# A change to a kernel

A Trainium2 kernel in raw Bass. Each change is traced through the code before it is run; then its result is given, and at the end why.

## The inputs

From the reference program:

~~~python
D_MODEL = 1024
BATCH = 1
SEQ = 256
DEPTH = 2
N_MIXERS = 2
N_Q_HEADS = 8
N_KV_HEADS = 2
HEAD_DIM = D_MODEL // N_Q_HEADS
Q_PER_KV = N_Q_HEADS // N_KV_HEADS
ROT_DIM = HEAD_DIM // 4
ROPE_THETA = 500000.0
WINDOW = 128
BLOCK = 128
D_RNN = 3 * D_MODEL // 2
N_RNN_BLOCKS = 16
RNN_BLOCK_W = D_RNN // N_RNN_BLOCKS
CONV_W = 4
CONV_LEFT = 2
LRU_C = 8.0
D_FF = 4 * D_MODEL
DN_ALPHA = (2.0 * DEPTH) ** 0.25
DN_BETA = (8.0 * DEPTH) ** -0.25
LN_EPS = 1e-5
ADA_INIT = 0.5
N_ATTN_LAYERS = (DEPTH + N_MIXERS - 1) // N_MIXERS
N_RNN_LAYERS = DEPTH // N_MIXERS
DEPTH_2 = 1
GRID_W = 64
CTX_LEN = 256
D_HY = D_MODEL // 4
D_HG = D_MODEL // 2
D_FN = D_MODEL // 4
D_MIX = D_HY + D_HG + D_FN
HY_ORDER = 2
HY_SHORT_CONV = 3
HY_BANDS = 16
HY_EMB_DIM = 1 + 2 * HY_BANDS
HY_FILTER_HIDDEN = 64
HY_DECAY_TARGET = 1e-2
HY_FAST_DECAY_PCT = 0.3
HY_SLOW_DECAY_PCT = 1.5
D_HY_PROJ = (HY_ORDER + 1) * D_HY
HG_HEAD_DIM = 128
HG_HEADS = D_HG // HG_HEAD_DIM
HG_CHUNK = 64
FN_GROUPS = 4
def setup_inputs(seed=0):
    out = dict(first_inputs(seed))
    for name, value in second_inputs(seed + 1).items():
        if name != "x":
            out[name + "_2"] = value
    return out
def setup_inputs(seed=0):
    import zlib
    import numpy as np
    out = dict(_drawn_inputs(seed))
    spreads = {}
    factors = {'attn_sinks': 8.0,
     'rnn_conv_b': 3.234,
     'rnn_b_a': 31.35,
     'rnn_b_x': 27.615,
     'ctx_2': 25.58,
     'c_ctx_2': 8.0,
     'hy_conv_b_2': 4.297,
     'hy_filt_b1_2': 2.976,
     'hy_filt_b2_2': 2.761,
     'hy_bias_2': 2.977,
     'hg_norm_g_2': 2.816,
     'fn_b_2': 8.0,
     'fn_norm_g_2': 2.697,
     'hy_filt_freq_2': 2.799,
     'hy_norm_g_2': 4.267}
    for name, (base, spread) in spreads.items():
        noise = np.random.default_rng([zlib.crc32(name.encode()), seed]).standard_normal(out[name].shape)
        drawn = base * np.exp(spread * noise) if base else spread * noise
        out[name] = __import__('jax').numpy.asarray(drawn.astype(out[name].dtype))
    for name, factor in factors.items():
        out[name] = (out[name] * factor).astype(out[name].dtype)
    return out
~~~

## The kernel

This version passes the check below. Parts that the changes do not touch are left out, as marked.

~~~python
import collections
import math
import numpy as np
import concourse.bass as bass
from concourse import mybir
F32 = mybir.dt.float32
F32R = mybir.dt.float32r
U32 = mybir.dt.uint32
I32 = mybir.dt.int32
ALU = mybir.AluOpType
ACT = mybir.ActivationFunctionType
AX = mybir.AxisListType.X
D, S, P = 1024, 256, 128
KT = D // P
WIN = 128
BW = 96
NT, NGR, QUAD = 12, 4, 32
TILES = [(g, i) for g in range(NGR) for i in range(3)]
NE = 16
DEPTH = 2
ALPHA = (2.0 * DEPTH) ** 0.25
LN_EPS, RMS_EPS = 1e-5, 1e-6
CH = 2048
HALF = CH // 2
RING = 6
SLOTS = 4
N_CHUNKS = 278
N_STATIC = 364
NG = 4
CAP = 640
def _cols(spec):
    at, out = 0, {}
    for name, n in spec:
        out[name] = (at, at + n)
        at += n
    return out, at
PCOL, PN = _cols([("ada_b", 96), ("ada_b2", 48), ("ln_g", 32), ("ln_b", 32), ("n1g", 8), ("n2g", 8),
                  ("fing", 8), ("hycw", 18), ("hycb", 6), ("hybias", 4), ("hyg", 2), ("lb", 8),
                  ("hgg", 4), ("fnb", 2), ("fng", 2), ("sinks", 8), ("rb", 16), ("rw", 128),
                  ("fnw", 256), ("eps5", 1), ("eps6", 1)])
RCOL, RN = _cols([("cw", 4 * NT), ("cb", NT), ("ba", 2 * NT), ("bx", 2 * NT), ("lam", 2 * NT)])
FCOL, FN = _cols([("w1", 64), ("w2", 64), ("w3", 1024), ("b1", 1), ("b2", 1), ("fr", 1)])
TCOL, TN = _cols([("ropec", 256), ("ropes", 256), ("roper", 32), ("amask", 512)])
T2COL, T2N = _cols([("dc", 512), ("ds", 512), ("ic", 512), ("is", 512), ("flc", 512), ("fls", 512),
                    ("fcc", 128), ("fcs", 128), ("lmask", 1024), ("iota", 16), ("zf", 256), ("decf", 512), ("decb", 512)])
W_QKV, W_ATT, W_MLP0, W_RNN, W_MLP1, W_IN2, W_OUT2, W_MOE, W_END = 0, 12, 20, 84, 120, 184, 212, 220, 412
W_Q, W_V, W_FZ, W_ZP, W_G = (W_IN2 + n for n in (8, 12, 16, 18, 24))
RNN_SEQ = [("z", t, j) for t in range(NT) for j in range(2)] + [("o", t, 0) for t in range(NT)]
RNN_AT = {key: W_RNN + n for n, key in enumerate(RNN_SEQ)}
A2_TURNS = ((0,), (1,), (2,), (3,), (4,), (5,), (), ())
A2_ORDER = [8, 9, 10, 11, 12, 13, 14, 6, 15, 16, 7, 17] + list(range(6)) + list(range(18, 24))
RNN_CHUNKS = {("z", t): 2 if t < 8 else 1 for t in range(2, NT)} | {("o", t): 1 for t in (0, 1, 2, 3, 5, 6, 9, 10)}
ADA_ORDER = [0, 4, 1, 5, 2, 6, 3, 7] + list(range(8, 48))
ADA_COL = [2 * j for j in ADA_ORDER] + [96 + 2 * j for j in A2_ORDER]
E_PIECES = [0, 1, 8, 16, 17, 18, 19]
# ... lines 56 to 65 stand in the diff
    MOE_SEQ += [(q, kind, n) for q, kind in ((_p + 1, "g"), (_p, "d"), (_p + 1, "u")) if q < 16 for n in range(4)]
MOE_AT = {key: W_MOE + n for n, key in enumerate(MOE_SEQ)}
EXPERTS = ((0, 0), (1, 0), (1, 1), (1, 2), (0, 1), (1, 3), (2, 0), (2, 1), (0, 2), (2, 2), (2, 3), (3, 0), (0, 3), (3, 1), (3, 2), (3, 3))
SCATTERS = {7: 1, 12: 2, 14: 0}
SCATTER_ORDER = (1, 2, 0, 3)
Y_SUMS, Y_LOW = {4: 2, 8: 6, 12: 10}, {1: 4, 2: 8, 0: 12, 3: 14}
XG_BANKS = ((4, 6), (5, 7), (2, 3), (4, 6))
MCOL, MN = _cols([("tri", 128), ("slot", CAP), ("mine", 5)])
SQ_LN, SQ_CTX, SQ_POS, SQ_FN, SQ_HY, SQ_MOE, SQ_END = (0, 8, 12, 16), 4, 20, 24, 25, 26, 30
def stream_order():
    mlp = "ww" + "wawaww" * 8
    pieces = lambda chunks: "".join(2 * c for c in chunks)
    order = "eeaa" + "aawaaww" + "eawaaww" + "aawaaww" + "www" + pieces("ee" + "a" * 6 + "wa" * 4 + mlp)
    for t in range(2, NT):
        order += "ww" + "aa" * RNN_CHUNKS.get(("z", t), 0)
    for t in range(NT):
        order += "w" + "aa" * RNN_CHUNKS.get(("o", t), 0)
    mlp = "ww" + "".join("w" + "a" * (len(turn) > 0) + "w" + "a" * (len(turn) > 1) + "ww" for turn in A2_TURNS)
    order += pieces(mlp + "aaw" * 2 + "aa" + "w" * 10 + "w" * 4 + "w" * 96)
    assert len(order) == 2 * N_CHUNKS
    out, n = [], {"w": 0, "a": 0, "e": 0}
    for kind in order:
        out.append((kind, n[kind]))
        n[kind] += 1
    assert n["w"] == W_END
    return out
STREAM = stream_order()
W_AT = [c for c, (kind, _) in enumerate(STREAM) if kind == "w"]
ADA_AT = [c for c, (kind, _) in enumerate(STREAM) if kind != "w"]
WHOLE = [W_ATT <= w < W_MLP0 or W_RNN <= w < W_MLP1 for w in range(W_END)]
SPLIT = [w for w in range(W_END) if not WHOLE[w]]
def x_splits(n):
    return 4 * (n - (n > MOD_LN1))
def split_upto(w):
    return w - sum(WHOLE[:w])
X_MOE = 40
NEXT_X = ((0,), (1,), (2,), (3,), (4, 5), (6, 7), (), (), (0, 1, 2), (3, 4, 5), (6, 7), (), (), (), (), ())
def tiles_of(p):
    return group_tiles(EXPERTS[p][0])
def group_tiles(i):
    return (0, 1) if i == 0 else (i + 1,)
def tiles_upto(p):
    return sum(len(tiles_of(q)) for q in range(p + 1))
Sems = collections.namedtuple("Sems", """
    x_pos in_rnn in_c in_c8 in_par in_x in_att in_c2 in_gw in_late in_filt in_sel out
    w_high w_low used ada ada_pe mod_set x_alpha
    act dve
    lam_abs lam_exp silu_c8 silu_c silu_c2 ones
    t2 x_high x_low x_whole x_add x_scaled x_next sums
    qk_mm qk_out rope_mm rope_ps qk v_out score_mm sc smax exp prob pt_mm pt pv_mm ot
    mean_mm xc sq var_mm root
    relu relu2 h_high h_low
    xp gt xcv xb gate_mm gate_ps gates tl scan gelu y_gated
    f_sig lb kp upd ato sin_mm sin_arg sin filt_mm hs kf_mm kf v_val kc kct_mm kct st_mm st
    q_sig q_out zp g_sig g_out fz conv_done
    level_mm picked out_q out_mm out_sq out_copy gated sum_mm out_rt o_diag out_root mix_high mix_low
    hy_tr vt2 dft_mm dft inv_mm yv mixed fa_mm fa fl_mm fy fn_mm
    rlogit rmax rexp go cnt order onehot diag comb_w cw_mm cw db_mm scat xt_mm xt xg_mm xg_high xg_low
    silu h ht_mm e_high e_low y_out y_add sc_mm final
""")
class Mem:
    def __init__(self, nc):
        self.nc = nc
        self.total = 53208
        self.base = (nc.sbuf_base + 31) // 32 * 32
        self.at = 0
        view, rounded, place = self.view, self.rounded, self.place
        PS = self.PS = nc.alloc_psum_tensor("ps", [P, 8, 512], F32)
        kt = lambda ap, n=KT: ap.rearrange("p (k t) -> p k t", k=n)
        self.kt = kt
        self.ring = view("ring", place(RING * HALF), RING * HALF)
        self.WH = rounded("w_high", place(SLOTS * HALF), SLOTS * HALF)
        aWL = place(SLOTS * HALF)
        self.WL = rounded("w_low", aWL, SLOTS * HALF)
        self.X = kt(view("x", place(2048), 2048))
        aT1, aT2, aC = place(2048), place(2048), place(2048)
        self.T1, self.T2 = kt(view("t_one", aT1, 2048)), kt(view("t_two", aT2, 2048))
        self.CB = view("cond", aC, 2048).rearrange("p (a n) -> p a n", a=2)
        self.MOD = view("mod", place(160), 160)
        self.PAR = view("par", place(PN), PN)
# ... lines 146 to 183 left out
        RM = view("rnn_misc", aM + 128, 7 * 2 * NT)
        self.cs, self.hba, self.hbx, self.cs2, *self.lam_t = (RM[:, 2 * NT * n:2 * NT * (n + 1)] for n in range(7))
        aG = aB + 10256
        self.GW = view("gw", aG, NT * 4 * P + NGR * 4 * BW)
        self.GWO = self.GW[:, 0:NT * 4 * P].rearrange("p (t o n) -> p t o n", t=NT, o=4)
        self.GWB = self.GW[0:BW, NT * 4 * P:].rearrange("p (g o n) -> p g o n", g=NGR, o=4)
        assert aG + NT * 4 * P + NGR * 4 * BW <= self.total
        pbt = lambda n, a, k: view(n, a, 256 * k).rearrange("p (b t) -> p b t", b=k)
        pgidt = lambda n, a: view(n, a, 3072).rearrange("p (g i d t) -> p g i d t", g=2, i=3, d=2)
        self.GT, self.Y = pbt("gt", aB, NT), pbt("y", aT1, NT)
        self.TA, self.AA, self.TI = pgidt("ta", aB + 3072), pgidt("aa", aB + 6144), pgidt("ti", aX + 2048)
        self.HSC = view("hsc", aXL + 1024, 1536).rearrange("p (i d t) -> p i d t", i=3, d=2)
        self.XCV = pbt("xcv", aWL, 9)
        self.XP = view("xp", aWL + 2304, 780).rearrange("p (a t) -> p a t", a=3)
        self.XB3 = view("xb_three", aWL + 3084, 512, BW).rearrange("p (g t) -> p g t", g=2)
# ... lines 199 to 335 left out
def tensor_program(nc, m, s, arrived):
    pe, PS = nc.tensor, m.PS
    def mm(out, stationary, moving, start, stop):
        return pe.matmul(out, stationary, moving, start=start, stop=stop, skip_group_check=True)
# ... lines 340 to 347 left out
    def out_tile(w, out, src, order=range(KT), fresh=True):
        pe.wait_ge(s.w_low, split_upto(w + 1))
        for k in order:
            ins = mm3(out, weight(w, k * P), pair(src, slice(None), k), k == order[0] and fresh, k == order[-1])
# ... lines 352 to 370 left out
    def heads(p, part, tiles):
# ... lines 372 to 374 left out
        for tile in tiles:
            for k in range(2):
                lo = k * 512 + (tile - 4 * "ABC".index(part)) * P
                ins = mm3(PS[:, tile // 2, (tile % 2) * 256:(tile % 2 + 1) * 256], weight(w, lo), pair(XIN, slice(None), 2 * p + k),
# ... lines 379 to 382 left out
    def values(p):
        w = QKV_AT[p, "C"]
        for b in range(2):
            for k in range(2):
                ins = mm3(PS[:, 5, b * 256:(b + 1) * 256], pair(XIN, slice(None), 2 * p + k, slice(b * P, (b + 1) * P)), weight(w, k * 512 + 256, 256),
# ... lines 388 to 464 left out
    weighted(0)
    scores(3)
    weighted(1)
    for j in range(2, 4):
        ada_piece(E_PIECES[3 + j], PS[:, 2, j:j + 1])
    attend(2)
    attend(3)
    weighted(2)
    weighted(3)
    pe.wait_ge(s.ot, 4)
    for n in range(KT):
        piece = whole(W_ATT + n)
        for k in range(KT):
            ins = mm(PS[:, 4 + n // 2, (n % 2) * 256:(n % 2 + 1) * 256], piece[:, k * P:(k + 1) * P], m.OT[:, k, :], k == 0, k == KT - 1)
        ins.then_inc(s.used, 1)
    def layer_norm(r):
        for k in range(KT):
            pe.wait_ge(s.x_add, 8 * r + k + 1)
            ins = mm(m.MEAN, m.ONES, m.X[:, k, :], k == 0, k == KT - 1)
        ins.then_inc(s.mean_mm, 1)
        for k in range(KT):
            if k % 2 == 0:
                pe.wait_ge(s.sq, SQ_LN[r] + k // 2 + 1)
            ins = mm(m.VAR, m.ONES, m.T2[:, k, :], k == 0, k == KT - 1)
        ins.then_inc(s.var_mm, 1)
    def square_sums(sq0, var, sq, n):
        for k in range(n):
            if k % 2 == 0:
                pe.wait_ge(s.sq, sq0 + k // 2 + 1)
            ins = mm(var, m.ONES, sq[:, k, :], k == 0, k == n - 1)
        ins.then_inc(s.var_mm, 1)
    def first_tiles(w0, x_low):
        for p in range(4):
            pe.wait_ge(s.x_low, x_low + p)
            for n in range(3):
                if p == 0:
                    pe.wait_ge(s.w_low, split_upto(w0 + n + 1))
                for k in (2 * p, 2 * p + 1):
                    ins = mm3(PS[:, n // 2, (n % 2) * 256:(n % 2 + 1) * 256], weight(w0 + n, k * P), pair(XIN, slice(None), k), k == 0 and n != 1, k == KT - 1)
                if p == 3:
                    ins.then_inc(s.used, 1)
    def mlp(w0, t0, turns, x_low):
        for i in range(turns):
            t = t0 + i
            if i == 0 and x_low is not None:
                if t >= 1:
                    pe.wait_ge(s.relu, 2 * t)
                first_tiles(w0, x_low)
            for a in range(2):
                if t >= 1:
                    pe.wait_ge(s.relu, 2 * t + a - 1)
                for j in range(2):
                    if i > 0 or x_low is None or (a, j) == (1, 1):
                        first = not (i == 0 and x_low is not None)
                        out_tile(w0 + 8 * i + 2 * a + j, PS[:, a, j * 256:(j + 1) * 256], XIN, fresh=first)
            for a in range(2):
                pe.wait_ge(s.h_low, 2 * t + a + 1)
                for j in range(2):
                    second_product(w0 + 8 * i + 4 + 2 * a + j, pair(m.H1, slice(None), a, slice(j * 256, (j + 1) * 256)), t % 8 == 0 and a == 0 and j == 0,
                                   t % 8 == 7 and a == 1 and j == 1)
    layer_norm(0)
    mlp(W_MLP0, 0, 8, x_splits(MOD_LN0) + 1)
    layer_norm(1)
    square_sums(SQ_CTX, PS[:, 7, 0:256], m.CTX_SQ, KT)
    def z_half(t, j):
        if t >= 2 and j == 0:
            pe.wait_ge(s.gt, t - 1)
        piece = whole(RNN_AT["z", t, j])
        for k in range(KT):
            ins = mm(PS[:, t % 2, j * 256:(j + 1) * 256], piece[:, k * P:(k + 1) * P], m.XF[:, k, :], k == 0, k == KT - 1)
        ins.then_inc(s.used, 1)
    def first_z():
        pieces = [whole(RNN_AT["z", 0, j]) for j in range(2)]
        for k in range(KT):
            if k % 2 == 0:
                pe.wait_ge(s.x_whole, k // 2 + 1)
            for j in range(2):
                ins = mm(PS[:, 0, j * 256:(j + 1) * 256], pieces[j][:, k * P:(k + 1) * P], m.XF[:, k, :], k == 0 and j == 0, k == KT - 1)
                if k == KT - 1:
                    ins.then_inc(s.used, 1)
# ... lines 545 to 566 stand in the diff
        for k in range(KT):
            if t == NT - 1 and k in (2, 4, 6):
                ins.then_inc(s.sums, 1)
            ins = mm(PS[:, 4 + k // 2, (k % 2) * 256:(k % 2 + 1) * 256], piece[:, k * P:(k + 1) * P], m.Y[:, t, :], t == 0 and k % 2 == 0, False)
        ins.then_inc(s.used, 1)
    first_z()
    z_of(1)
# ... lines 574 to 591 stand in the diff
    mlp(W_MLP1, 8, 8, x_splits(MOD_LN2) + 1)
    layer_norm(3)
    square_sums(SQ_POS, m.VAR, m.T2, KT)
    filt = lambda n: m.fp(n)
    def filters(step):
        if step == 0:
            pe.wait_ge(s.in_filt, 16)
            pe.wait_ge(s.in_late, 48)
            mm(PS[0:64, 4, 0:256], filt("w1")[0:33, :], m.tab("zf", 33), True, True).then_inc(s.sin_mm, 1)
        elif step == 1:
            pe.wait_ge(s.sin, 1)
            mm(PS[0:64, 5, 0:256], filt("w2"), m.h1, True, True).then_inc(s.sin_mm, 1)
        elif step < 6:
            o, b = (step - 2) // 2, (step - 2) % 2
            pe.wait_ge(s.sin, 2)
            mm(PS[:, 4 + 2 * o + b, :], m.h2[:, b * P:(b + 1) * P], filt("w3")[:, o * 512:(o + 1) * 512], True, True).then_inc(s.filt_mm, 1)
        else:
            o = step - 6
            pe.wait_ge(s.hs, 4)
            for r, (tb, src) in enumerate((("dc", m.HS), ("ds", m.HD))):
                for f in range(2):
                    for b in range(2):
                        ins = mm(PS[:, 4 + 2 * o + r, f * 256:(f + 1) * 256], m.tab(tb)[:, b * 256 + f * P:b * 256 + (f + 1) * P], src[:, o, b, :], b == 0, b == 1)
                ins.then_inc(s.kf_mm, 1)
    filters_after = {1: (0,), 2: (1,), 3: (2,), 4: (3,), 5: (4, 5), 6: (6, 7)}
    for p in range(4):
        pe.wait_ge(s.x_low, x_splits(MOD_POS) + p + 1)
        for t in range(2):
            if p == 0:
                pe.wait_ge(s.w_low, split_upto(W_IN2 + t + 1))
            for k in (2 * p, 2 * p + 1):
                ins = mm3(PS[:, t, :].rearrange("p (s t) -> p s t", s=2), weight(W_IN2 + t, k * P), (m.XH[:, :, k, :], m.XL[:, :, k, :]), k == 0, k == KT - 1)
            if p == 3:
                ins.then_inc(s.used, 1)
    filters(0)
    for t in range(2, 8):
        bank = t % 4
        w = W_IN2 + t
        if t >= 4:
            pe.wait_ge(s.f_sig, t - 3)
        pe.wait_ge(s.w_low, split_upto(w + 1))
        for k in range(KT):
            ins = mm3(PS[:, bank, :].rearrange("p (s t) -> p s t", s=2), weight(w, k * P), (m.XH[:, :, k, :], m.XL[:, :, k, :]), k == 0, k == KT - 1)
        ins.then_inc(s.used, 1)
        for step in filters_after.get(t, ()):
            filters(step)
    def in_tiles(w, bank):
        for j in range(2):
            out_tile(w + j, PS[:, bank, j * 256:(j + 1) * 256], XIN)
    def values_of(half):
        w = W_V + half
        pe.wait_ge(s.w_low, split_upto(w + 1))
        for b in range(4):
            if half == 0:
                pe.wait_ge(s.f_sig, 5 + b)
            for k in range(2):
                kk = 2 * half + k
                x = tuple(t[:, b // 2, kk, (b % 2) * P:(b % 2 + 1) * P] for t in (m.XH, m.XL))
                ins = mm3(PS[:, b, :], x, weight(w, k * 512, 512), kk == 0, kk == KT - 1)
        ins.then_inc(s.used, 1)
    def level(lev):
        if lev == 0:
            pe.wait_ge(s.q_out, 2)
        else:
            pe.wait_ge(s.picked, lev)
            pe.wait_ge(s.upd, lev)
        if lev < 8:
            pe.wait_ge(s.kp, lev + 1)
        for h in range(4):
            for b in range(2):
                q_at, k_at = h * S + b * P, h * S + (b if lev < 8 else 1 - b) * P
                kp = m.KP[:, k_at:k_at + P] if lev < 8 else m.block(m.aKSF, m.aKPB, P, k_at, P)
                qp = m.block(m.aQSB, m.aQPF, 1 << (lev - 1), q_at, P) if lev else m.Q[:, q_at:q_at + P]
                ins = mm(PS[:, 4 + h // 2, ((h % 2) * 2 + b) * P:((h % 2) * 2 + b + 1) * P], kp, qp, True, True)
        ins.then_inc(s.level_mm, 1)
    def context_turned():
        pe.wait_ge(s.kc, 1)
        pe.wait_ge(s.v_val, 4)
        for n in range(16):
            ins = pe.transpose(PS[:, n // 4, (n % 4) * P:(n % 4 + 1) * P], m.Fg[:, 1, n // 2, (n % 2) * P:(n % 2 + 1) * P], m.ident)
# ... lines 672 to 747 left out
    def mixed_out(blocks):
        for k in blocks:
            pe.wait_ge(s.mix_low, MIX_AT[k])
            for n in range(4):
                w = W_OUT2 + n
                pe.wait_ge(s.w_low, split_upto(w + 1))
                ins = mm3(PS[:, n // 2, (n % 2) * 256:(n % 2 + 1) * 256], weight(w, k * P), pair(m.MXS, slice(None), k), k == 6 and n % 2 == 0, k == 5)
# ... lines 755 to 827 left out
    for r in range(4):
# ... lines 829 to 831 left out
        for part in range(2):
            for j in range(2):
                ins = tokens(PS[:, XG_BANKS[r][part], j * 256:(j + 1) * 256], part, 2 * r + j, slice(0, 256))
# ... lines 835 to 847 left out
    def other_tokens():
        pe.wait_ge(s.scat, 5)
        pe.wait_ge(s.cw, 1)
        for k in range(KT):
            pe.wait_ge(s.xg_high, 4 + max(k - 1, 0))
            tokens(PS[:, 4 + k % 2, 0:CAP - 256], 0, k, slice(256, CAP)).then_inc(s.xg_mm, 1)
            pe.wait_ge(s.xg_low, 4 + max(k - 1, 0))
            tokens(PS[:, 6 + k % 2, 0:CAP - 256], 1, k, slice(256, CAP)).then_inc(s.xg_mm, 1)
    def hidden(p, kind, n):
        w = MOE_AT[p, kind, n]
        pe.wait_ge(s.w_low, split_upto(w + 1))
        for a, tile in enumerate(tiles_of(p)):
            for k in (2 * n, 2 * n + 1):
# ... lines 861 to 866 left out
                slots = slice(tile * P, (tile + 1) * P)
# ... lines 868 to 892 left out
    def down(p):
# ... lines 894 to 896 left out
        for n in range(4):
            w = MOE_AT[p, "d", n]
            pe.wait_ge(s.w_low, split_upto(w + 1))
            for a in range(len(tiles_of(p))):
                if n == 0:
                    pe.wait_ge(s.e_low, tiles_upto(p - 1) + a + 1)
                for half in range(2):
# ... lines 904 to 907 left out
                    ins = mm3(PS[:, bank, :], pair(m.HB, slice(None), a, n), weight(w, half * 512, 512), start, stop)
            ins.then_inc(s.used, 1)
    def scatter(i, r):
# ... lines 911 to 914 left out
        for d in (2 * r, 2 * r + 1):
            out, blk = PS[:, 6 + r % 2, (d % 2) * 256:(d % 2 + 1) * 256], slice(d * P, (d + 1) * P)
# ... lines 917 to 940 left out
def scalar_program(nc, m, s, arrived, cvec, ccol, par, rpar, xT, tab, ident_d, gw, ctxT, posT, tab2, fpar, moe_tab):
    act, PS = nc.scalar, m.PS
    op = Order(act, s.act)
    split = [0]
    def A(out, in_, func, inc=None, **k):
        op(act.activation, out, in_, func, inc=inc, **k)
# ... lines 947 to 967 left out
    def first_x(p):
        act.wait_ge(s.mod_set, p + 1)
        act.wait_ge(s.in_x, 16)
        for k in (2 * p, 2 * p + 1):
            A(m.T2[:, k, :], m.X[:, k, :], ACT.Identity, s.t2 if k % 2 else None, scale=m.combo[:, k:k + 1], bias=m.MOD[:, k:k + 1], apart=True)
        A(m.XH[:, 0, 2 * p:2 * p + 2, :], m.T2[:, 2 * p:2 * p + 2, :], ACT.Copy, s.x_high)
    def shifted(n, shift):
        for k in range(KT):
            if k % 2 == 0:
                act.wait_ge(s.t2, 4 * n + k // 2 + 1)
            if n == MOD_LN1:
                A(m.XF[:, k, :], m.T2[:, k, :], ACT.Identity, s.x_whole if k % 2 else None, bias=shift[:, k:k + 1], apart=True)
            else:
                A(m.XH[:, 0, k, :], m.T2[:, k, :], ACT.Identity, s.x_high if k % 2 else None, bias=shift[:, k:k + 1], apart=True)
    def next_x(n, blocks):
        for k in blocks:
            act.wait_ge(s.x_scaled, 8 * n + k + 1)
            A(m.X[:, k, :], m.T1[:, k, :], ACT.Identity, s.x_next, bias=m.combo[:, 16 + k:17 + k], apart=True)
# ... lines 986 to 990 left out
    def root(n, dst, src, scale, eps):
        act.wait_ge(s.var_mm, n)
        A(dst, src, ACT.Sqrt, s.root, scale=scale, bias=m.par(eps))
# ... lines 994 to 1008 left out
            act.wait_ge(s.used, QKV_AT[3, "C"] + 1)
            A(m.VT, PS[:, 5, :].rearrange("p (b n) -> p b n", b=2), ACT.Copy, s.v_out, apart=True)
    act.dma_start(m.RPAR, rpar).then_inc(s.in_rnn, 16)
    act.dma_start(m.CB[:, 1, :], cvec[1:2, :].broadcast_to([P, D])).then_inc(s.in_c2, 16)
    act.dma_start(m.COND[2], cvec[2:3, :].broadcast_to([P, D])).then_inc(s.in_c2, 16)
    batches = ((0, 0), (0, 1), (1, 0), (1, 1))
    def scores(n):
        a = n % 2
        sm = m.SM[:, 32 * n:32 * n + 32]
        act.wait_ge(s.smax, n + 1)
        A(sm[:, 12:16], sm[:, 4:8], ACT.Exp)
        for h in range(4):
            A(m.SC[:, a, h, :], m.SC[:, a, h, :], ACT.Exp, s.exp if h == 3 else None, bias=sm[:, 8 + h:9 + h], accum_out=sm[:, 16 + h:17 + h], apart=h > 0)
    def attend(n):
        act.wait_ge(s.pt_mm, n + 1)
        A(m.PT[:, n % 2, :, :, :], PS[:, 6:8, :].rearrange("p b (h k q) -> p (b h) k q", h=2, k=2), ACT.Copy, s.pt, apart=True)
    def weighted(n):
        g, b = batches[n]
        act.wait_ge(s.pv_mm, n + 1)
        A(m.OT[:, 4 * g:4 * g + 4, b * P:(b + 1) * P], PS[:, (0, 1, 3, 0)[n], :].rearrange("p (h q) -> p h q", h=4), ACT.Copy, s.ot, apart=True)
    scores(0)
    scores(1)
    act.wait_ge(s.lam_abs, 1)
    A(m.lam_t[1], m.lam_t[1], ACT.Exp, s.lam_exp)
    attend(0)
    attend(1)
    scores(2)
    weighted(0)
    weighted(1)
    scores(3)
    attend(2)
    attend(3)
    weighted(2)
    weighted(3)
    for h in range(2):
        A(m.X[:, 4 * h:4 * h + 4, :], m.X[:, 4 * h:4 * h + 4, :], ACT.Copy, s.x_alpha, scale=ALPHA, apart=h > 0)
    act.wait_ge(s.in_c2, 32)
    A(m.CB[:, 1, :], m.CB[:, 1, :], ACT.Silu, s.silu_c2)
    A(m.COND[2], m.COND[2], ACT.Silu, s.silu_c2)
    high_upto(W_MLP0 + 4)
    def mlp(w0, t0, turns):
        for i in range(turns):
            t, w = t0 + i, w0 + 8 * i
            high_upto(w + 5)
            if t % 8 > 0:
                next_x(2 * (t // 8), NEXT_X[t - 1])
            for a in range(2):
                act.wait_ge(s.used, w + 2 * a + 2)
                if t >= 1:
                    act.wait_ge(s.relu2, 2 * t + a - 1)
                A(m.R1[:, a, :], PS[:, a, :], ACT.Relu, s.relu, apart=True)
                act.wait_ge(s.relu2, 2 * t + a + 1)
                A(m.H1[0][:, a, :], m.R2[:, a, :], ACT.Copy, s.h_high, apart=True)
                high_upto(w + 7)
            high_upto(w + 12)
    layer_norm(0)
    root(1, m.RSTD, m.VAR, 1.0 / D, "eps5")
    shifted(MOD_LN0, m.combo[:, 32:40])
    act.dma_start(m.CTX0, ctxT).then_inc(s.in_c2, 16)
    act.dma_start(m.GW, gw).then_inc(s.in_gw, 16)
    mlp(W_MLP0, 0, 3)
    act.wait_ge(s.in_c2, 48)
    for i in range(4):
        A(m.CTX_SQ[:, 2 * i:2 * i + 2, :], m.CTX0[:, 2 * i:2 * i + 2, :], ACT.Square, s.sq, apart=True)
        mlp(W_MLP0 + 8 * (3 + i), 3 + i, 1)
    mlp(W_MLP0 + 56, 7, 1)
    layer_norm(1)
    root(2, m.RSTD, m.VAR, 1.0 / D, "eps5")
    shifted(MOD_LN1, m.combo[:, 32:40])
    root(3, m.RSTD_CTX, PS[:, 7, 0:256], 1.0 / D, "eps6")
    next_x(1, range(8))
    def z_of(t):
        act.wait_ge(s.used, RNN_AT["z", t, 1] + 1)
        if t >= 3:
            act.wait_ge(s.xcv, t - 2)
        else:
            act.wait_ge(s.xp, 1)
        A(m.XP[:, t % 3, 2:258], PS[:, t % 2, 0:256], ACT.Copy, apart=True)
        A(m.GT[:, t, :], PS[:, t % 2, 256:512], ACT.Copy, s.gt, apart=True)
    def shared_rows(t):
# ... lines 1089 to 1110 stand in the diff
            col = NT * d + t
            A(m.AA[:, g % 2, i, d, :], m.TA[:, g % 2, i, d, :], ACT.Exp, s.gates if d else None, scale=m.cs2[:, col:col + 1], bias=m.cs2[:, col:col + 1], apart=d > 0)
        for d in range(2):
            col = NT * d + t
            A(m.TA[:, g % 2, i, d, :], m.TA[:, g % 2, i, d, :], ACT.Tanh, scale=m.cs[:, col:col + 1], bias=m.cs[:, col:col + 1], apart="two")
    def inputs_scale(g):
        A(m.TA[:, g % 2, :, :, :], m.TA[:, g % 2, :, :, :], ACT.Sqrt, s.tl, scale=0.25)
    def gate_gelu(lo, hi):
        A(m.GT[:, lo:hi, :], m.GT[:, lo:hi, :], ACT.Gelu_apprx_tanh, s.gelu, apart=True)
    z_of(0)
    z_of(1)
    shared_rows(0)
# ... lines 1123 to 1151 stand in the diff
    high_upto(W_MLP1 + 4)
    layer_norm(2)
    root(4, m.RSTD, m.VAR, 1.0 / D, "eps5")
    shifted(MOD_LN2, m.combo[:, 32:40])
    act.dma_start(m.CTX, ctxT).then_inc(s.in_late, 16)
    act.dma_start(m.POS, posT).then_inc(s.in_late, 16)
    act.dma_start(m.TAB2, tab2).then_inc(s.in_late, 16)
    def rms_rows(src, n, sq, norm, eps_count, ready, sums=None):
        for k in range(0, n, 2):
            if ready is not None:
                act.wait_ge(ready[0], ready[1] + k * ready[2] // 2)
            A(sq[:, k:k + 2, :], src[:, k:k + 2, :], ACT.Square, s.sq, apart=True)
        root(eps_count, m.RSTD, m.VAR if sums is None else sums, 1.0 / norm, "eps6")
    mlp(W_MLP1, 8, 7)
    modulated(MOD_CTX, 1)
    mlp(W_MLP1 + 56, 15, 1)
    layer_norm(3)
    root(5, m.RSTD, m.VAR, 1.0 / D, "eps5")
    rms_rows(m.X, KT, m.T2, D, 6, (s.x_pos, 1, 1))
    shifted(MOD_POS, m.MOD[:, 96:104])
    act.wait_ge(s.x_low, x_splits(MOD_POS) + 4)
    act.dma_start(m.FPAR, fpar).then_inc(s.in_filt, 16)
    act.wait_ge(s.lam_abs, 2)
    A(m.LB[:, 0:8], m.LB[:, 0:8], ACT.Exp, s.lam_exp)
    def filters(step):
        if step < 2:
            act.wait_ge(s.sin_arg, step + 1)
            dst = m.h2 if step else m.h1
            A(dst, dst, ACT.Sin, s.sin)
        elif step >= 6:
            o = step - 6
            for r in range(2):
                act.wait_ge(s.kf_mm, 2 * o + r + 1)
                A(m.KFv[:, o, r, :, :], PS[:, 4 + 2 * o + r, :].rearrange("p (f c) -> p f c", f=2), ACT.Copy, s.kf, apart=True)
    filters_after = {1: (0,), 2: (1,), 3: (2,), 4: (3,), 5: (4, 5), 6: (6, 7)}
    for t in range(8):
        high_upto(W_IN2 + t + 4)
        act.wait_ge(s.used, W_IN2 + t + 1)
        A(m.Fg[:, :, t, :], PS[:, t % 4, :].rearrange("p (s t) -> p s t", s=2), ACT.Sigmoid, s.f_sig, apart=True)
        if t == 0:
            act.wait_ge(s.lb, 1)
        A(m.Fg[:, :, t, :], m.Fg[:, :, t, :], ACT.Identity, scale=m.LB[:, 8 + t:9 + t], bias=m.LB[:, t:t + 1])
        for step in filters_after.get(t, ()):
            filters(step)
    A(m.KX, m.Fg[:, 0, :, :].rearrange("p n t -> p (n t)"), ACT.Identity, s.kf, scale=-1.0, bias=m.ONES[:, 0:1])
    for n in range(2):
        high_upto(W_Q + 2 * n + 5)
        act.wait_ge(s.used, W_Q + 2 * n + 2)
        A(m.SG[:, n, :], PS[:, 6 + n, :], ACT.Sigmoid, s.q_sig, apart=True)
    def keys(lev):
        act.wait_ge(s.level_mm, lev)
        act.wait_ge(s.upd, lev)
        n = 1 << (lev - 1)
        A(m.KP.rearrange("p (g s t) -> p g s t", s=2, t=n), m.block(m.aKSF, m.aKPB, n, 0, 1024), ACT.Copy, s.kp)
    high_upto(W_V + 5)
    keys(1)
    high_upto(W_V + 6)
    keys(2)
    high_upto(W_V + 7)
    keys(3)
    act.wait_ge(s.used, W_V + 4)
    for b in range(4):
        A(m.Vv[:, b, :], PS[:, b, :], ACT.Copy, s.v_val, apart=True)
    def hyena_in(n):
        high_upto(W_ZP + 2 * n + 5)
        act.wait_ge(s.used, W_ZP + 2 * n + 2)
        A(m.ZP[:, 2 * n:2 * n + 2, 1:257], PS[:, (7, 6, 7)[n], :].rearrange("p (n t) -> p n t", n=2), ACT.Copy, s.zp, apart=True)
    def gates_in(n):
        high_upto(W_G + 2 * n + 5)
        act.wait_ge(s.used, W_G + 2 * n + 2)
        A(m.SGg[:, n, :], PS[:, 6 + n, :], ACT.Sigmoid, s.g_sig, apart=True)
    def hyena_turned(o):
        act.wait_ge(s.hy_tr, o + 1)
        A(m.VT2[:, :, :], PS[:, 2, :].rearrange("p (b c) -> p b c", b=2), ACT.Copy, s.vt2, apart=True)
    high_upto(W_FZ + 4)
    keys(4)
    high_upto(W_FZ + 5)
    act.wait_ge(s.used, W_FZ + 2)
    A(m.FZ[:, :, :], PS[:, 6, :].rearrange("p (n t) -> p n t", n=2), ACT.Copy, s.fz, apart=True)
    act.wait_ge(s.kct_mm, 1)
# ... lines 1232 to 1237 left out
    A(m.ST[:, :, :], PS[:, 0:2, :].rearrange("p b (n v) -> p (b n) v", n=4), ACT.Copy, s.st, scale=-1.0, apart=True)
# ... lines 1239 to 1252 left out
    for n in range(2):
        A(m.FZ[:, n, :], PS[:, 1, n * 256:(n + 1) * 256], ACT.Identity, bias=m.par("fnb", n), apart=True)
# ... lines 1255 to 1264 left out
    def scaled_output(k, src, gain):
        A(m.MXS[0][:, k, :], src, ACT.Copy, s.mix_high, scale=gain)
# ... lines 1267 to 1274 left out
    A(m.ORT, PS[:, 6, 0:8], ACT.Sqrt, s.out_rt, scale=1.0 / P, bias=m.par("eps6"))
# ... lines 1276 to 1284 left out
    for k in range(KT):
        if k % 2 == 0:
            act.wait_ge(s.t2, 4 * MOD_MOE + k // 2 + 1)
        A(m.T2[:, k, :], m.T1[:, k, :], ACT.Identity, s.x_high if k % 2 else None, bias=m.MOD[:, 120 + k:121 + k], apart=True)
    act.wait_ge(s.in_att, 32)
    A(m.NEG, m.ident, ACT.Copy, None, scale=-1.0)
# ... lines 1291 to 1293 left out
    for b in range(2):
        A(PR[:, b, :], PS[:, 4 + b, 0:NE], ACT.Exp, s.rexp, bias=st[:, b:b + 1], accum_out=st[:, 2 + b:3 + b], apart=b > 0)
# ... lines 1296 to 1356 left out
def vector_program(nc, m, s, arrived):
    vv, PS = nc.vector, m.PS
# ... lines 1359 to 1367 left out
    def modulation(junk, conds=((0, 0),), only=range(2), last=True):
        for j in only:
            c = ADA_AT[2 * ada[0] + j]
            vv.wait_ge(arrived[c % RING], 16 * (c // RING + 1))
            for n, (v, off) in enumerate(conds):
                col = ADA_COL[ada[0]] + off + j
                second = len(junk) == 2 and dotted[0] % 2 == 1
                dotted[0] += 1
                op(vv.tensor_tensor_reduce, junk[second], m.piece(c), m.COND[v], 1.0, 0.0, ALU.mult, ALU.add, m.MOD[:, col:col + 1],
# ... lines 1377 to 1379 left out
    def bias(a, n, name, j):
        op(vv.tensor_tensor, m.MOD[:, a:a + n], m.MOD[:, a:a + n], m.par(name, j, n), ALU.add)
    def modulated(n, src, scale, shift, s_=0):
        for p in range(4):
            for k in (2 * p, 2 * p + 1):
                op(vv.tensor_scalar, m.T2[:, k, :], src[:, k, :], scale[:, k:k + 1], shift[:, k:k + 1], ALU.mult, ALU.add, inc=s.t2 if k % 2 else None, apart=k > 0)
        return lambda: [low_part(n, p, s_) for p in range(4)]
    def low_part(n, p, s_):
        vv.wait_ge(s.x_high, x_splits(n) + p + 1)
        k = slice(2 * p, 2 * p + 2)
        op(vv.tensor_tensor, m.XL[:, s_, k, :], m.T2[:, k, :], m.XH[:, s_, k, :].bitcast(F32), ALU.subtract, inc=s.x_low, apart=True)
    def normalized(n, src, scale, shift):
        def scaled(p):
            for k in (2 * p, 2 * p + 1):
                op(vv.scalar_tensor_tensor, m.T2[:, k, :], src[:, k, :], scale[:, k:k + 1], m.RSTD, ALU.mult, ALU.mult, inc=s.t2 if k % 2 else None, apart=k > 0)
# ... lines 1395 to 1420 left out
    def layer_norm(r, n_root, scale, shift, nxt_alpha):
# ... lines 1422 to 1429 left out
        if scale is not None:
            op(vv.tensor_scalar, combo[:, 40:48], m.MOD[:, scale:scale + 8], 1.0, None, ALU.add)
# ... lines 1432 to 1437 left out
        if scale is not None:
# ... lines 1439 to 1450 left out
    def modulate_norm(n, xnorm, gname, shift, scale, s_=0):
        sc2 = m.combo[:, 0:8]
        op(vv.tensor_scalar, sc2, m.MOD[:, scale:scale + 8], 1.0, None, ALU.add)
# ... lines 1454 to 1457 left out
    def dots(cols):
        for col in cols:
            c = ADA_AT[4 * (col % 8 // 2) + 2 * (col // 8) + col % 2]
            vv.wait_ge(arrived[c % RING], 16 * (c // RING + 1))
            op(vv.tensor_tensor_reduce, m.junk_first[dotted[0] % 2], m.piece(c), m.CB[:, 0, :], 1.0, 0.0, ALU.mult, ALU.add, m.MOD[:, col:col + 1], inc=s.ada, apart=dotted[0] % 2 == 1)
            dotted[0] += 1
    def set_mod(p):
        two = slice(2 * p, 2 * p + 2)
# ... lines 1466 to 1495 left out
        op(vv.tensor_tensor, qk, qk, cos, ALU.mult, apart=True)
# ... lines 1497 to 1526 left out
    lam = m.rp("lam", 0, 2 * NT)
# ... lines 1528 to 1542 left out
    bias(20, 12, "ada_b", 20)
    op(vv.tensor_scalar, m.gate1, m.MOD[:, 16:24], 1.0, None, ALU.add)
    def recurrent_constants():
# ... lines 1546 to 1557 left out
        op(vv.tensor_scalar, m.hba, m.rp("ba", 0, 2 * NT), 0.5, None, ALU.mult)
        op(vv.tensor_scalar, m.hbx, m.rp("bx", 0, 2 * NT), 0.5, None, ALU.mult)
# ... lines 1560 to 1569 left out
    bias(32, 8, "ada_b", 32)
    def conditions():
        col = ADA_COL[ada[0]]
        if col < 96:
            return ((0, 0),)
        return ((1, 0), (2, 48)) if col < 112 else ((1, 0),)
# ... lines 1576 to 1602 left out
    bias(40, 32, "ada_b", 40)
# ... lines 1604 to 1613 left out
    def convolved(t):
        xc = m.XCV[:, t % 9, :]
        vv.wait_ge(s.gt, t + 1)
        op(vv.tensor_scalar, xc, m.XP[:, t % 3, 0:256], m.rp("cw", t), m.rp("cb", t), ALU.mult, ALU.add, apart=True)
        for j in range(1, 4):
            op(vv.scalar_tensor_tensor, xc, m.XP[:, t % 3, j:j + 256], m.rp("cw", NT * j + t), xc, ALU.mult, ALU.add, inc=s.xcv if j == 3 else None)
# ... lines 1620 to 1622 left out
    def scan_inputs(g):
        W2, AA = (ap[:, g % 2, :, :, :].rearrange("p i d t -> p (i d t)") for ap in (m.TI, m.AA))
        for i in range(3):
            t = 3 * g + i
            vv.wait_ge(s.gates, t + 1)
            op(vv.scalar_tensor_tensor, m.TI[:, g % 2, i, :, :], m.TI[:, g % 2, i, :, :], 1.0, m.XCV[:, t % 9, :].unsqueeze(1).broadcast_to([P, 2, S]), ALU.add, ALU.mult, apart=True)
        op(vv.scalar_tensor_tensor, W2, AA, 1.0, W2, ALU.add, ALU.mult)
    def scans(g, i, last):
        for d in range(2):
            at = slice(None, None, -1 if d else 1)
            op(vv.tensor_tensor_scan, m.HSC[:, i, d, at], m.AA[:, g % 2, i, d, at], m.TI[:, g % 2, i, d, at], 0.0, ALU.mult, ALU.add,
               inc=s.scan if d and last else None, apart=i > 0 or d > 0)
    def group(g):
        scan_inputs(g)
        W2, TL = (ap[:, g % 2, :, :, :].rearrange("p i d t -> p (i d t)") for ap in (m.TI, m.TA))
# ... lines 1638 to 1643 left out
        tiles = slice(3 * g, 3 * g + 3)
# ... lines 1645 to 1647 left out
    def last_group():
        scan_inputs(3)
        vv.wait_ge(s.tl, 4)
        for i in range(3):
            t = 9 + i
            W2 = m.TI[:, 1, i, :, :]
            op(vv.tensor_tensor, W2, W2, m.TA[:, 1, i, :, :], ALU.mult)
            for d in range(2):
                at = slice(None, None, -1 if d else 1)
                op(vv.tensor_tensor_scan, m.HSC[:, i, d, at], m.AA[:, 1, i, d, at], m.TI[:, 1, i, d, at], 0.0, ALU.mult, ALU.add, apart=d > 0)
# ... lines 1658 to 1678 left out
    bias(72, 24, "ada_b", 72)
# ... lines 1680 to 1684 left out
    bias(144, 16, "ada_b2", 0)
# ... lines 1686 to 1692 left out
    bias(96, 24, "ada_b2", 0)
# ... lines 1694 to 1877 left out
    bias(120, 24, "ada_b2", 24)
# ... lines 1879 to 1969 left out
    def products(p):
        vv.wait_ge(s.used, MOE_AT[p, "u", 3] + 1)
        for a, tile in enumerate(tiles_of(p)):
# ... lines 1973 to 1975 left out
            col = 4 * tile + EXPERTS[p][1]
            op(vv.scalar_tensor_tensor, m.HE[:, a, :], m.SGe[:, a, :], CW[:, col:col + 1], PS[:, 2 + a, :], ALU.mult, ALU.mult, inc=s.h, apart=True)
# ... lines 1978 to 1990 left out
    def result_lows(p):
        i, j = EXPERTS[p]
        if j == 3:
            for c in range(2):
# ... lines 1995 to 1997 left out
                else:
                    half = slice(c * 512, (c + 1) * 512)
# ... lines 2000 to 2110 left out
def kernel(**inputs):
    import concourse.bacc as bacc
    from concourse.bass_utils import run_bass_kernel_spmd as run
    I = {k: np.asarray(v) for k, v in inputs.items()}
# ... lines 2115 to 2136 left out
    own = [np.array([r for r in range(P) if r // QUAD != i]) for i in range(3)]
    channel = np.zeros((NT, P), np.int64)
    for t, (g, i) in enumerate(TILES):
        channel[t, own[i]] = BW * (4 * g + i) + np.arange(BW)
        channel[t, QUAD * i:QUAD * (i + 1)] = BW * (4 * g + 3) + QUAD * i + np.arange(QUAD)
    def tile_cols(v):
        return v.reshape(-1, NT * P)[:, channel.reshape(-1)].reshape(-1, P).T
    wa, wx = I["rnn_w_a"][0], I["rnn_w_x"][0]
    gates = np.stack([wa[0], wx[0], wa[1], wx[1]], 2)
    gwo, gwb = np.zeros((NT, P, 4, P), np.float32), np.zeros((NGR, P, 4, BW), np.float32)
    for t, (g, i) in enumerate(TILES):
        rows = own[i]
        gwo[t][rows[:, None], :, rows[None, :]] = gates[4 * g + i].transpose(0, 2, 1)
    for g in range(NGR):
        gwb[g, 0:BW] = gates[4 * g + 3]
    gw = np.concatenate([gwo.transpose(1, 0, 2, 3).reshape(P, -1), gwb.transpose(1, 0, 2, 3).reshape(P, -1)], axis=1)
    rnn_in = I["rnn_w_in"][0].reshape(D, 2, NT * P)[:, :, channel.reshape(-1)].reshape(KT, P, 2, NT, P).transpose(3, 2, 1, 0, 4).reshape(NT, 2, P, HALF)
# ... lines 2154 to 2165 left out
    weights = np.concatenate([attn_in] + [halves(w) for w in (out_tiles(I["attn_w_out"][0]), mlp(I["mlp_w1"][0], I["mlp_w2"][0]))] + [rnn]
# ... lines 2167 to 2171 left out
    stream = np.stack([weights[n] if kind == "w" else next(adas) for kind, n in STREAM[:N_STATIC]])
# ... lines 2173 to 2200 left out
~~~

## The check

Each version is built for the chip and then run in the instruction-level simulator with its race detector on. The run must end, and the outputs must be finite and agree with the reference within bounds. A version can fail by a data race, a semaphore race, a deadlock, NaN or inf, wrong values, a read of memory that it has not written, or a refusal by the build. The simulator fills memory that was never written with NaN and refuses most reads of bytes that still belong to an earlier tile.

## Change 1, to the kernel above

~~~diff
--- before.py
+++ after.py
@@ -56,10 +56,6 @@
 QKV_PARTS = ("ABC", "ABC", "ABC", "CAB")
 QKV_AT = {(p, part): 3 * p + n for p, parts in enumerate(QKV_PARTS) for n, part in enumerate(parts)}
 ROPE = (4, 0, 1, 2, 3)
-def own_unit(t):
-    return 4 * (t // 3) + t % 3
-def shared_unit(g):
-    return 4 * g + 3
 MOD_FIRST, MOD_LN0, MOD_LN1, MOD_LN2, MOD_CTX, MOD_POS, MOD_MOE = range(7)
 MOE_SEQ = [(0, "g", n) for n in range(4)] + [(0, "u", n) for n in range(4)]
 for _p in range(16):
@@ -545,22 +541,20 @@
     def z_of(t):
         z_half(t, 0)
         z_half(t, 1)
-    def gate_half(unit, d, p, weights, x):
-        if unit >= 1:
-            pe.wait_ge(s.gate_ps, 2 * (unit - 1) + d + 1)
-        for n in range(2):
-            ins = mm(PS[0:p, 2 + d, n * 256:(n + 1) * 256], weights[:, 2 * d + n, :], x, True, True)
-        ins.then_inc(s.gate_mm, 1)
-    def own_gates(t):
+    def gates_of(t):
+        g, i = t // 3, t % 3
+        rows = slice(QUAD * i, QUAD * (i + 1))
         if t == 0:
             pe.wait_ge(s.in_gw, 16)
-        pe.wait_ge(s.xcv, t + 1)
-        for d in range(2):
-            gate_half(own_unit(t), d, P, m.GWO[:, t, :, :], m.XCV[:, t % 9, :])
-    def shared_gates(g):
         pe.wait_ge(s.xb, 3 * g + 3)
         for d in range(2):
-            gate_half(shared_unit(g), d, BW, m.GWB[:, g, :, :], m.XB3[:, g % 2, :])
+            if t >= 1:
+                pe.wait_ge(s.gate_ps, 2 * (t - 1) + d + 1)
+            for n in range(2):
+                mm(PS[:, 2 + d, n * 256:(n + 1) * 256], m.GWO[:, t, 2 * d + n, :], m.XCV[:, t % 9, :], n == 0, False)
+            for n in range(2):
+                ins = mm(PS[rows, 2 + d, n * 256:(n + 1) * 256], m.GWB[:, g, 2 * d + n, rows], m.XB3[:, g % 2, :], False, True)
+            ins.then_inc(s.gate_mm, 1)
     def out_of(t):
         piece = whole(RNN_AT["o", t, 0])
         pe.wait_ge(s.y_gated, t // 3 + 1 if t < NT - 3 else t - NT + 7)
@@ -574,18 +568,16 @@
     z_of(2)
     for g in range(3):
         z_half(3 * g + 3, 0)
-        own_gates(3 * g)
+        gates_of(3 * g)
         z_half(3 * g + 3, 1)
-        own_gates(3 * g + 1)
+        gates_of(3 * g + 1)
         z_half(3 * g + 4, 0)
-        own_gates(3 * g + 2)
+        gates_of(3 * g + 2)
         z_half(3 * g + 4, 1)
-        shared_gates(g)
         z_of(3 * g + 5)
     for i in range(3):
         out_of(i)
-        own_gates(9 + i)
-    shared_gates(3)
+        gates_of(9 + i)
     for t in range(3, NT):
         out_of(t)
     layer_norm(2)
@@ -1089,22 +1081,15 @@
         rows = slice(QUAD * (t % 3), QUAD * (t % 3 + 1))
         act.wait_ge(s.xcv, t + 1)
         A(m.XB3[rows, (t // 3) % 2, :], m.XCV[rows, t % 9, :], ACT.Copy, s.xb, apart=True)
-    def own_gates(t):
+    def gates_of(t):
         g, i = t // 3, t % 3
         if g >= 2 and i == 0:
             act.wait_ge(s.scan, g - 1)
         for d in range(2):
             col = NT * d + t
-            act.wait_ge(s.gate_mm, 2 * own_unit(t) + d + 1)
+            act.wait_ge(s.gate_mm, 2 * t + d + 1)
             A(m.TA[:, g % 2, i, d, :], PS[:, 2 + d, 0:256], ACT.Tanh, scale=0.5, bias=m.hba[:, col:col + 1], apart=True)
             A(m.TI[:, g % 2, i, d, :], PS[:, 2 + d, 256:512], ACT.Tanh, s.gate_ps, scale=0.5, bias=m.hbx[:, col:col + 1], apart=True)
-    def shared_gates(g):
-        for d in range(2):
-            act.wait_ge(s.gate_mm, 2 * shared_unit(g) + d + 1)
-            for i in range(3):
-                col, rows = NT * d + 3 * g + i, slice(QUAD * i, QUAD * (i + 1))
-                A(m.TA[rows, g % 2, i, d, :], PS[rows, 2 + d, 0:256], ACT.Tanh, scale=0.5, bias=m.hba[rows, col:col + 1], apart=d > 0 or i > 0)
-                A(m.TI[rows, g % 2, i, d, :], PS[rows, 2 + d, 256:512], ACT.Tanh, s.gate_ps if i == 2 else None, scale=0.5, bias=m.hbx[rows, col:col + 1], apart=True)
     def decays(t):
         g, i = t // 3, t % 3
         for d in range(2):
@@ -1123,29 +1108,27 @@
     z_of(2)
     shared_rows(1)
     for g in range(3):
-        own_gates(3 * g)
         shared_rows(3 * g + 2)
+        gates_of(3 * g)
         z_of(3 * g + 3)
-        own_gates(3 * g + 1)
+        gates_of(3 * g + 1)
         if g > 0:
             inputs_scale(g - 1)
             gate_gelu(3 * g - 3, 3 * g)
-        own_gates(3 * g + 2)
+        gates_of(3 * g + 2)
         z_of(3 * g + 4)
         shared_rows(3 * g + 3)
-        shared_gates(g)
         decays(3 * g)
         z_of(3 * g + 5)
         shared_rows(3 * g + 4)
         decays(3 * g + 1)
         decays(3 * g + 2)
-    own_gates(9)
     shared_rows(11)
-    own_gates(10)
+    gates_of(9)
+    gates_of(10)
     inputs_scale(2)
     gate_gelu(6, 12)
-    own_gates(11)
-    shared_gates(3)
+    gates_of(11)
     for t in range(9, 12):
         decays(t)
     inputs_scale(3)
~~~

### Trace

**Step 1, the hunks in order.**
- Helpers: `own_unit` and `shared_unit` go; `gate_mm` and `gate_ps` are renumbered.
- PE bodies: `gate_half`, `own_gates` and `shared_gates` become `gates_of(t)`. It touches PSUM banks 2 and 3, `m.GWO`, `m.GWB`, `m.XCV`, `m.XB3`, and semaphores `in_gw`, `xb`, `gate_ps`, `gate_mm`. The PE wait on `xcv` goes.
- PE order: `gates_of` takes the places of `own_gates`; both `shared_gates` calls go.
- ACT bodies: one `gates_of(t)` fills `TA` and `TI` on all partitions; the row-wise `shared_gates` goes.
- ACT order: `shared_rows(3g+2)` and `shared_rows(11)` move ahead of the first gates of their group.

**Step 2, the arithmetic.** Does the sum in the bank equal what the two units gave? The host fills `gwo[t]` only at `own[i]` rows and columns, so the other 32 rows and 32 columns are zero. For i=1 the zero output columns are 32..63. `channel[t, QUAD*i:QUAD*(i+1)] = BW*(4*g+3) + QUAD*i + arange(QUAD)` puts shared channels 32..63 of the block on those partitions. `XB3` receives `XCV[rows]` at the same rows, so its row r is shared channel r. `GWB[:, g, 2*d+n, rows]` is [96, 32] against moving [96, 256], giving [32, 256] into `PS[rows, ...]`. On those partitions the total is 0 plus the shared result; elsewhere it is the own result. The index 2d+n selects a or x of direction d, as before. The values agree.

**Step 3, accumulate bits.** Take t=0, d=0, bank 2. The own n=0 product has start True. By the Trainium skill's PSUM page this clears the bits of the whole bank over the quadrants written; M=128 covers all four. Columns 0..255 are overwritten and their bits set. Own n=1 has start False and finds columns 256..511 clear, so it overwrites and sets them. The shared n=0 and n=1 products have start False and find set bits in quadrant i, so they add. No second start clears the first half. For t=11 the next own n=0 clears the bits again, so nothing of t=10 survives. Bank 3 behaves alike for d=1.

**Step 4, operand legality.** Stationary and moving both start at partition 0 with K=96. Output starts at 0, 32 or 64 with 32 partitions, which are column tile positions, and a quadrant is not crossed. One output is 256 fp32, 1 KiB, inside one bank. Do two row tiles write one bank? Both products start at row 0, and K=96 exceeds 64 rows, so neither sits at a separate row tile. The tensor-engine page says matmuls start and end in program order, so the `gate_mm` increment on the last shared product covers all four. `GWB` and `XB3` are plain fp32 views, as in the removed product, and `mm` passes `skip_group_check=True`.

**Step 5, is `XCV` ready without the `xcv` wait?** PE now has `pe.wait_ge(s.xb, 3 * g + 3)`. For t=0 that is 3, produced by ACT `shared_rows(0)`, `(1)`, `(2)`, the last after `act.wait_ge(s.xcv, t + 1)` with value 3. Hence the convolutions of tiles 0..2 are complete. For t=7 it is 9, covering tiles 6..8; for t=11 it is 12. Only `shared_rows` is printed as raising `xb`. The `in_gw` wait at t=0 covers both weight tables.

**Step 6, counts of `gate_mm` and `gate_ps`.** PE raises `gate_mm` once per (t, d): t=0 gives 1 and 2, t=5 gives 11 and 12, t=11 gives 23 and 24. ACT waits for `2*t+d+1`: the same numbers. ACT raises `gate_ps` after the `TI` read. PE at t=1, d=0 waits for 1, at d=1 for 2; at t=11 for 21 and 22. The `TA` read precedes the `TI` read on ACT's strict FIFO, so the bank is not overwritten while being read. The old total of 32 becomes 24. No printed line outside the pair waits on either name; unprinted lines cannot be judged.

**Step 7, deadlock at the first trip.** PE: z 0, 1, 2, then `z_half(3,0)`, needing `gt` 2, then `gates_of(0)`, needing `xb` 3. ACT runs `z_of(2)`, `shared_rows(1)`, `shared_rows(2)` before its own `gates_of(0)`. `shared_rows(2)` needs `xcv` 3, and `convolved(2)` needs `gt` 3 from `z_of(2)`. No edge leads back to the gates. ACT then wants z tile 3, whose second half PE issues right after `gates_of(0)`. PE's `gates_of(1)` wants `gate_ps` 1 and 2, already given before `z_of(3)` on ACT. `z_half(4,0)` wants `gt` 3, present. The trip ends with `z_of(5)` wanting `gt` 4, from `z_of(3)`.

**Step 8, middle and last.** At g=2, ACT `shared_rows(8)` needs `xcv` 9, and tile 8 passed `z_of(8)` in trip g=1. ACT's gates of 6 then wait `scan` 1, as formerly. DVE gets group 1's `tl` only from `inputs_scale(1)`, after `gates_of(7)`. Could `convolved(8)` sit behind it? The old order also ran `shared_rows(8)` before `inputs_scale(1)`, with an `xcv` 9 wait, so such a placement would have hung already. At the tail, PE does `out_of(0)` (`y_gated` 1), then `gates_of(9)` with `xb` 12. ACT now issues `shared_rows(11)` first; it needs `convolved(11)`, whose `gt` 12 comes from `z_of(11)`. The skipped `own_gates(9)` signalled only PE through `gate_ps`.

**Step 9, the stream ring.** PE now holds the piece of `z_half(3,1)` until `xcv` 3 rather than 1. Could DVE need a modulation piece that this blocks? After that w piece, the stream has four `a` pieces for z tile 3, and six slots hold them all. Only a piece behind z tile 4 would need the slot. DVE's interleaving with `convolved(2)` is left out, so a small risk remains.

**Step 10, reuse of `XB3` and `XCV`.** `shared_rows(6)` overwrites slot 0 of `XB3`, read by gates 0..2. ACT has by then waited `gate_mm` 6 in `gates_of(2)`. `shared_rows(9)` overwrites slot 1 after `gates_of(8)`, beyond the 12 needed for tiles 3..5. The early `shared_rows(5)` and `(8)` fill rows of slots already in their own group. `convolved(9)` overwrites `XCV` slot 0 after `gt` 10, raised by `z_of(9)`, which follows ACT's wait for `gate_mm` 14; tile 0's readers ended at 2. `XCV` and `XB3` lie in the `WL` area, but `gates` 12, from `decays(11)`, comes after `gate_mm` 24.

**Step 11, `TA` and `TI`.** The removed `shared_gates` had one non-`apart` op, needed for rows written twice. Each location now has one gate write, on all 128 partitions. The bias columns `NT*d+t` match per-tile channel order on every partition. `decays` starts with `apart=d > 0`, false at d=0, so its first in-place consumer is ordered behind the gate writes. The `scan` wait at g>=2 still protects slot g%2.

**Step 12, weighing.** No printed line yields a fault. The riskiest new access is the accumulating write to `PS[rows, 2 + d, ...]`, closed by `n == 0` as the sole start over all quadrants and the zero columns of `gwo`. Next is the later z piece in step 9. The forecast is a pass, with residual doubt on the unprinted DVE order and on the builder's handling of 96-row, 32-column products.

Verdict before the run: it passes the check (chance of passing: 88 in 100).

### Result

The version passed the check. It also gave the right result on a Trainium2 chip.

## Why change 1 passed

A near version deadlocked:

~~~text
DeadlockException: Deadlock detected!
simulate(): machine quiescent with 50 timeline(s) still parked — deadlock:
  core 0 I-2968: parked on SemWait { wait: SyncWait { sync_type: semaphore, id: 164, ant_name: Some("gate_mm"), wait_mode: sem_ge_imm, wait_value: Some(1), wait_reg: None }, receive_overhead_ns: 8 }
  core 0 I-511: parked on SemWait { wait: SyncWait { sync_type: semaphore, id: 115, ant_name: Some("used"), wait_mode: sem_ge_imm, wait_value: Some(92), wait_reg: None }, receive_overhead_ns: 0 }
[cut]
~~~

From that version to this one:

~~~diff
--- before.py
+++ after.py
@@ -1109,6 +1109,6 @@
     shared_rows(1)
     for g in range(3):
+        shared_rows(3 * g + 2)
         gates_of(3 * g)
-        shared_rows(3 * g + 2)
         z_of(3 * g + 3)
         gates_of(3 * g + 1)
@@ -1124,6 +1124,6 @@
         decays(3 * g + 1)
         decays(3 * g + 2)
+    shared_rows(11)
     gates_of(9)
-    shared_rows(11)
     gates_of(10)
     inputs_scale(2)
~~~

The easiest place to break was the first group's order on ACT. PE's `gates_of(0)` now waits `s.xb, 3 * g + 3`, which is 3, before its first product, and raises `gate_mm` only after the shared product. The third `xb` increment comes from ACT's `shared_rows(2)`. ACT's own `gates_of(0)` begins with a wait for `gate_mm` 1. In this version `shared_rows(3 * g + 2)` stands before `gates_of(3 * g)`, and `shared_rows(11)` before `gates_of(9)`, so `xb` 3, 6, 9 and 12 never depend on a gate product of their own group.

The near version had these pairs swapped. Its message shows I-2968 parked on `gate_mm` >= 1, likely ACT in `gates_of(0)`; PE would be parked on `xb` 3, in the cut part. The second line, `used` >= 92, is the increment of z tile 3's second half (84 + 7 + 1), which PE issues after `gates_of(0)`. Its waiter is likely the ring refill.

In the original, PE's `own_gates` waited for `xcv` t + 1 and not for `xb`, and `shared_gates` came after `shared_rows(3g+2)` on ACT.

The rule is a circular wait between two in-order programs, and comes from the code and the message. The values hold because each bank has one start, `n == 0`, over all four quadrants, by the skill's `has_written` rule. The chip result agrees.

The trace in hindsight. The forecast was right. Step 7 decided it: `shared_rows(2)` precedes ACT's `gates_of(0)`, and "No edge leads back to the gates". The tail is closed the same way in step 8.

Step 9, "Only a piece behind z tile 4 would need the slot": counting from the held piece, four `a` pieces and the first half of z tile 4 fill the six slots, so tile 4's own second half already needs it. Step 11, "its first in-place consumer": the first op of `decays` reads `TA` and writes `AA`; the in-place Tanh follows. Step 10, "tile 0's readers ended at 2": that holds for PE, but DVE's `scan_inputs(0)` reads `XCV` tile 0 later, after `gates` 1 from `decays(0)`.

Step 9 rested on left-out DVE lines. The result settles that doubt and the one about 96-row, 32-column products. Step 12 ranked the accumulation as riskiest; the near version failed over the ACT order instead.

To carry over. When a merge of two products makes one engine's wait cover inputs from a whole group, check on the producing engine that the last of those inputs is issued before that engine's first wait on the merged result, in the first group and in the tail.
